# A change to a kernel

A Trainium2 kernel in Tile. Each change is traced through the code before it is run; then its result is given, and at the end why.

## The inputs

From the reference program:

~~~python
D_MODEL = 1024
BATCH = 1
SEQ = 256
DEPTH = 2
POOL_WINDOWS = (2, 4, 8, 16)
N_POOL_GROUPS = len(POOL_WINDOWS)
POOL_WIDTH = D_MODEL // 2
POOL_GROUP = POOL_WIDTH // N_POOL_GROUPS
RET_HEADS = 4
RET_QK_DIM = 64
RET_V_DIM = 128
RET_WIDTH = RET_HEADS * RET_V_DIM
RET_CHUNK = 128
ROPE_BASE = 10000.0
AB_SPLITS = (POOL_WIDTH,
             POOL_WIDTH + RET_HEADS * RET_QK_DIM,
             POOL_WIDTH + 2 * RET_HEADS * RET_QK_DIM,
             POOL_WIDTH + 2 * RET_HEADS * RET_QK_DIM + RET_WIDTH)
AB_IN = POOL_WIDTH + 2 * RET_HEADS * RET_QK_DIM + 2 * RET_WIDTH
AB_OUT_IN = POOL_WIDTH + RET_WIDTH
HGRN_HEADS = 8
HGRN_EXPAND = 128
HGRN_FDIM = HGRN_HEADS * HGRN_EXPAND
HGRN_V_DIM = D_MODEL // HGRN_HEADS
HGRN_CHUNK = 32
C_SPLITS = (HGRN_FDIM, 2 * HGRN_FDIM, 2 * HGRN_FDIM + D_MODEL)
C_IN = 2 * HGRN_FDIM + 2 * D_MODEL
PEER_HEADS = 8
PEER_NKEYS = 128
PEER_EXPERTS = PEER_NKEYS * PEER_NKEYS
PEER_KEY_DIM = 256
PEER_HALF = PEER_KEY_DIM // 2
def setup_inputs(seed=0):
    out = dict(first_inputs(seed))
    for name, value in second_inputs(seed + 1).items():
        if name != "x":
            out[name + "_2"] = value
    return out
def setup_inputs(seed=0):
    import zlib
    import numpy as np
    out = dict(_drawn_inputs(seed))
    spreads = {}
    factors = {'pool_scale': 3.306, 'ret_norm_g': 3.698, 'hgrn_norm_g': 4.118}
    for name, (base, spread) in spreads.items():
        noise = np.random.default_rng([zlib.crc32(name.encode()), seed]).standard_normal(out[name].shape)
        drawn = base * np.exp(spread * noise) if base else spread * noise
        out[name] = jnp.asarray(drawn.astype(out[name].dtype))
    for name, factor in factors.items():
        out[name] = (out[name] * factor).astype(out[name].dtype)
    return out
~~~

## The kernel

This version passes the check below. Parts that the changes do not touch are left out, as marked.

~~~python
import math
from contextlib import ExitStack, nullcontext
import numpy as np
import concourse.bass as bass
import concourse.tile as tile
from concourse import mybir
from concourse.masks import make_identity
from concourse._compat import with_exitstack
F32 = mybir.dt.float32
F32R = mybir.dt.float32r
F16 = mybir.dt.float16
U32 = mybir.dt.uint32
# ... lines 13 to 15 left out
P = 128
T = 256
NT = 2
D = 1024
KT = D // P
META = 16
L = META + T
# ... lines 23 to 27 left out
EPS = 1e-6
LOWEST = -3.0e38
TG = 8
GSCALE = 1024.0
# ... lines 32 to 38 stand in the diff
class Kern:
    def __init__(self, ctx, tc, a):
        self.tc, self.nc, self.a = tc, tc.nc, a
        pool = lambda name, bufs, **kw: ctx.enter_context(tc.tile_pool(name=name, bufs=bufs, **kw))
        self.const = pool("const", 1)
        self.slots = pool("slots", 4)
        self.ring = pool("ring", 2)
        self.xt = pool("xt", 1)
        self.res = pool("res", 1)
        self.ohp = pool("ohp", 2)
        self.small = pool("small", 2)
        self.dram = pool("dram", 2, space=bass.MemoryType.DRAM)
        self.pacc = pool("pacc", 4, space=bass.MemoryType.PSUM)
        self.pmm = pool("pmm", 4, space=bass.MemoryType.PSUM)
        self.queue = []
        nc = self.nc
        self.ident = self.const.tile([P, P], F32, name="ident")
        make_identity(nc, self.ident)
        self.eps_ln = self.const.tile([P, 1], F32, name="eps_ln")
        nc.vector.memset(self.eps_ln, LN_EPS)
        self.eps_rms = self.const.tile([P, 1], F32, name="eps_rms")
        nc.vector.memset(self.eps_rms, EPS)
# ... lines 61 to 68 left out
    def mm(self):
        return self.pmm.tile([P, 512], F32, tag="mm", name="mm")
    def acc(self):
        return [self.pacc.tile([P, 512], F32, tag="acc", name="acc") for _ in range(2)]
    def slot(self):
        return Carve(self.slots.tile([P, 8192], F32, tag="slot", name="slot"))
    def xsplit_tiles(self):
        xh = self.xt.tile([P, KT, L], F32R, tag="xh", name="xh")
        xl = self.xt.tile([P, KT, L], F32R, tag="xl", name="xl")
        return xh, xl
    def tick(self):
        for g in list(self.queue):
            if next(g, self) is self:
                self.queue.remove(g)
    def drain(self):
        while self.queue:
            self.tick()
# ... lines 86 to 99 left out
    def behind(self, ins):
        return self.tc.issue_after(ins.ins) if ins is not None else nullcontext()
# ... lines 102 to 107 left out
    def split(self, hi, lo, src, scale=None):
        nc = self.nc
        if scale is None:
            self.last_copy = nc.scalar.copy(hi, src)
            return nc.vector.tensor_sub(lo, src, hi)
        else:
            nc.scalar.activation(hi, src, AF.Copy, scale=scale)
            return nc.vector.scalar_tensor_tensor(lo, src, scale, hi.bitcast(F32), op0=ALU.mult, op1=ALU.subtract)
    def feed(self, plan):
        self.pool_every = 0
        def pieces():
            n = 0
            for dram, ends in plan:
                for c in range(dram.shape[0]):
                    r = self.ring.tile([P, 1024], F32, tag="raw", name="raw", bufs=4)
                    i = c - (dram.shape[0] - TAIL)
                    if ends and i >= 0:
                        if i == 0:
                            tail = self.slot().take([TAIL, 2, 1024]).bitcast(F32R)
                        hi, lo = tail[:, i, 0], tail[:, i, 1]
                    else:
                        hi = self.ring.tile([P, 1024], F32R, tag="hi", name="hi", bufs=3)
                        lo = self.ring.tile([P, 1024], F32R, tag="lo", name="lo", bufs=3)
                    self.last_load = self.nc.sync.dma_start(out=r, in_=dram[c])
                    n += 1
                    if self.pool_every and n % self.pool_every == 0:
                        self.nc.scalar.copy(hi, r)
                        self.nc.gpsimd.tensor_sub(lo, r, hi)
                    else:
                        self.last = self.split(hi, lo, r)
                        self.last_hi = self.last_copy
                    yield hi, lo
        self.pieces = pieces()
        self.ahead = []
    def look(self, n, after=None):
        with ExitStack() as st:
            if after is not None:
                st.enter_context(self.tc.issue_after(after.ins))
            while len(self.ahead) < n:
                self.ahead.append(next(self.pieces, None))
    def wsplit(self, k=None):
        self.look(3)
        t = self.ahead.pop(0)
        return t if k is None else tuple(x.rearrange("p (k n) -> p k n", k=k) for x in t)
    def to_dmajor(self, xh, xl, src, off, rows, scale_cols=None):
        nc = self.nc
        n = src.shape[-1] // P
        per = min(512 // rows, n)
        last = None
        for k0 in range(0, n, per):
            ps = self.mm()
            m = min(per, n - k0)
            for i in range(m):
                k = k0 + i
                nc.tensor.transpose(ps[:, i * rows:(i + 1) * rows], src[:, k * P:(k + 1) * P],
                                    self.ident[:rows, :rows])
            if scale_cols is None:
                v = ps[:, :m * rows].rearrange("p (k t) -> p k t", k=m)
                last = self.split(xh[:, k0:k0 + m, off:off + rows], xl[:, k0:k0 + m, off:off + rows], v)
            else:
                for i in range(m):
                    k = k0 + i
                    last = self.split(xh[:, k, off:off + rows], xl[:, k, off:off + rows],
                                      ps[:, i * rows:(i + 1) * rows], scale=scale_cols[:, k:k + 1])
        return last
    def mm3(self, out, lhs, rhs, first, last):
        (ah, al), (bh, bl) = lhs, rhs
        nc = self.nc
        nc.tensor.matmul(out, ah, bh, start=first, stop=False)
        nc.tensor.matmul(out, ah, bl, start=False, stop=False)
        return nc.tensor.matmul(out, al, bh, start=False, stop=last)
    def bcast_row(self, out, dram_row):
        self.nc.sync.dma_start(out=out, in_=dram_row.partition_broadcast(P))
    def rstd(self, out, var, eps, scale=1.0):
        nc = self.nc
        self.last_sqrt = nc.scalar.activation(out, var, AF.Sqrt, bias=eps[:out.shape[0]], scale=scale)
# ... lines 184 to 194 left out
        return mv
    def scale_rows(self, y, src, tb, scale, row, op):
        nc = self.nc
        if tb:
# ... lines 199 to 212 stand in the diff
            hv = h[:, tb, HALVES[i]]
            nc.vector.scalar_tensor_tensor(hv, hv, ALPHA, pre[tb][i], op0=ALU.mult, op1=ALU.add)
            return nc.vector.bn_stats(out=st[tb][:, i], in_=hv)
        def scale(tb):
            mv = self.small.tile([P, 2], F32, name="mv")
            rs = self.small.tile([P, 1], F32, name="rs")
            nc.vector.bn_aggr(out=mv, in_=st[tb].rearrange("p a b -> p (a b)"))
            self.last_sqrt = nc.scalar.activation(rs, mv[:, 1:2], AF.Sqrt, bias=self.eps_ln)
            last = None
            for i, e in enumerate(HALVES):
                hv = h[:, tb, e]
                with self.behind(last if tb else None):
                    nc.vector.scalar_tensor_tensor(hv, hv, mv[:, 0:1], gb[:, 0, e], op0=ALU.subtract, op1=ALU.mult)
                if i == 0:
                    nc.vector.reciprocal(rs, rs)
                last = self.scale_rows(hv, hv, tb, rs, gb[:, 1, e], ALU.add)
            return last
        with self.tc.high_priority(URGENT):
            for i in range(2):
                add(0, i)
# ... lines 233 to 246 stand in the diff
            nc.scalar.activation(n[:, tb, e], h[:, tb, e], AF.Square, accum_out=ss[:, i:i + 1])
# ... lines 248 to 253 stand in the diff
    def rms_scale(self, src, rows=P):
        nc = self.nc
        mv = self.moments(src, rows)
        rs = self.small.tile([P, 1], F32, name="rs")
        nc.vector.scalar_tensor_tensor(rs[:rows], mv[:rows, 0:1], mv[:rows, 0:1], mv[:rows, 1:2],
                                       op0=ALU.mult, op1=ALU.add)
        self.rstd(rs[:rows], rs[:rows], self.eps_rms)
        return rs
    def load_rows(self, w, *rows):
        t = w.take([len(rows), D])
        for i, r in enumerate(rows):
            self.bcast_row(t[:, i], r)
        return t
    def spill(self, h):
        d = self.dram.tile([P, NT, D], F32, tag="h", name="hd")
        self.nc.gpsimd.dma_start(out=d, in_=h)
        return d
    def reload(self, w, d):
# ... lines 272 to 313 stand in the diff
            hi, lo = self.wsplit(4)
            for tb in range(NT):
                t = slice(META + tb * P, META + (tb + 1) * P)
                for i in range(4):
                    k = kk + i
                    self.mm3(ps[tb], (xh[:, k, t], xl[:, k, t]), (hi[:, i], lo[:, i]), k == 0, k == KT - 1)
            self.tick()
        return ps
    def proj_dm(self, xh, xl, off):
        hi, lo = self.wsplit(KT)
        ps = self.mm()[:, :L - off]
        for k in range(KT):
            self.mm3(ps, (hi[:, k], lo[:, k]), (xh[:, k, off:], xl[:, k, off:]), k == 0, k == KT - 1)
        self.tick()
        return ps
    def out_rows(self, n, y, accs, after=lambda k: None):
        def row(yk, w, tb, m, k):
            t, e = slice(tb * P, (tb + 1) * P), slice(m * 512, (m + 1) * 512)
            return self.mm3(accs[tb][m], (yk[0][:, t], yk[1][:, t]), (w[0][:, e], w[1][:, e]), k == 0, k == n - 1)
        nxt = y(0)
        for k in range(n - TAIL):
            cur, nxt = nxt, y(k + 1)
            w = self.wsplit()
            for tb in range(NT):
                for m in range(2):
                    row(cur, w, tb, m, k)
            self.tick()
            after(k)
        ys = [nxt] + [y(k) for k in range(n - TAIL + 1, n)]
        self.look(TAIL + NEXT)
        ws = [self.ahead.pop(0) for _ in range(TAIL)]
        for tb in range(NT):
# ... lines 346 to 352 stand in the diff
        keysT = ks.take([HEADS, 2, P])
        nc.sync.dma_start(out=keysT, in_=keys)
        qsb = [ks.take([2, T]) for _ in range(2)]
# ... lines 356 to 359 left out
        S = sc.take([HEADS, NT, 2, P])
        V = sc.take([NT, HEADS, 2, TOPK])
        I = sc.take([NT, HEADS, 2, TOPK]).bitcast(U32)
# ... lines 363 to 379 left out
        def abreast(gens):
            while gens:
                for g in list(gens):
                    c = next(g, self)
                    if c is self:
# ... lines 385 to 396 left out
        def finish(tb):
# ... lines 398 to 409 left out
            for p in range(2):
                e4 = eqt.rearrange("p (h s) k -> p h s k", h=HEADS)
                for i in range(2):
# ... lines 413 to 420 left out
                    nc.vector.tensor_reduce(out=f[:, p, s].unsqueeze(2), in_=eqt[:, s], axis=AX, op=ALU.add)
                    yield 1150
            nc.vector.tensor_reduce(out=sm, in_=g, axis=AX, op=ALU.add)
# ... lines 424 to 428 left out
            ps = self.mm()
            for i in range(3):
                nc.tensor.transpose(ps[:, i * P:(i + 1) * P], f[:, i], self.ident)
            c = slice(tb * P, (tb + 1) * P)
            twice = lambda v: v.unsqueeze(2).to_broadcast([P, P, 2])
            for i in range(2):
                nc.scalar.copy(trs[:, i, c], twice(ps[:, i * P:(i + 1) * P]))
# ... lines 436 to 446 left out
        def similar(h, q):
            qs = qsb[h % 2]
            for i in range(2):
                nc.scalar.copy(qs[:, i], q[i])
            yield
            s = self.mm().rearrange("p (t i n) -> p t i n", t=NT, i=2)
# ... lines 453 to 455 left out
            nc.scalar.copy(S[:, h], s)
            ready.append(h)
        def product():
            ps = self.mm().rearrange("p (i t) -> p i t", i=2)
            for i in range(2):
                hi, lo = self.wsplit(KT)
                for k in range(KT):
                    self.mm3(ps[:, i], (hi[:, k], lo[:, k]), (xh[:, k, META:], xl[:, k, META:]), k == 0, k == KT - 1)
                self.tick()
            return ps
# ... lines 466 to 472 stand in the diff
            self.queue.append(similar(h, q))
        act = [None] * 4
        half = NCHUNK // 2
# ... lines 476 to 487 left out
        def onehots(hf, tg):
            ts = slice(tg * TG, (tg + 1) * TG)
            oh2 = self.ohp.tile([P, TG, P], F16, tag="oh2", name="oh2")
            g = self.ohp.tile([P, TG, 2, 64], F16, tag="g", name="g")
            hi, lo = paired(g[:, :, 0]), paired(g[:, :, 1])
            nc.vector.tensor_tensor(hi, columns_of(hf * 64, (hf + 1) * 64), each(0, ts, 64), op=ALU.is_equal)
            nc.vector.tensor_tensor(paired(oh2), columns_of(0, P), each(1, ts, P), op=ALU.is_equal)
            nc.vector.tensor_tensor(lo, hi, each(3, ts, 64), op=ALU.mult)
            nc.vector.tensor_tensor(hi, hi, each(2, ts, 64), op=ALU.mult)
            return ts, oh2, g
        def apply(hf, ts, oh2, g):
            G = self.mm().rearrange("p (t j) -> p t j", t=TG)
# ... lines 500 to 502 left out
            for q in range(2):
                v = act[2 * hf + q][:, :, ts].rearrange("p j t -> p t j")
                nc.vector.scalar_tensor_tensor(v, G[:, :, q * 32:(q + 1) * 32], 1.0 / GSCALE, v,
                                               op0=ALU.mult, op1=ALU.mult)
        def gates(hf):
            last = None
            for tg in range(T // TG + 1):
                cur = onehots(hf, tg) if tg < T // TG else None
                yield 1700
                if last:
                    apply(hf, *last)
                    yield 700
                last = cur
        def coef(e):
# ... lines 517 to 519 left out
            self.split(ch, cl, act[q][:, j])
# ... lines 521 to 524 left out
        self.queue.append(self.paced(gates(0), BG_GATE))
# ... lines 526 to 528 left out
        self.queue.append(self.paced(gates(1), BG_GATE))
        accs = [self.acc() for _ in range(NT)]
        def after(e):
            if e == NCHUNK - 3:
                self.drain()
            if e == 40:
                self.queue.append(self.later(late(accs)))
            if e == 2 * NCHUNK - 8:
# ... lines 537 to 543 stand in the diff
        qk = A.take([2, NT, 256])
        v = A.take([NT, 512])
        sg = A.take([NT, 512])
        rot = A.take([2, NT, 64])
# ... lines 548 to 555 left out
        col = B.take([KT])
        yt = Y.take([2, KT, T]).bitcast(F32R)
# ... lines 558 to 569 left out
        def retention():
            for i in range(2):
# ... lines 572 to 574 left out
                for hp in range(2):
                    pt = self.mm()[:64].rearrange("p (h t) -> p h t", h=2)
                    for h in range(2):
                        for tb in range(NT):
                            s = (2 * hp + h) * 64
                            nc.tensor.transpose(pt[:, h, tb * P:(tb + 1) * P], qk[:, i, tb, s:s + 64], self.ident)
                    nc.scalar.copy(qT[:64, i, 2 * hp:2 * hp + 2], pt)
            yield
            for h in range(4):
                ps = self.mm()
# ... lines 585 to 593 left out
            oa = self.acc()
            for tb in range(NT):
                o = oa[tb]
                for h in range(4):
                    e = slice(h * P, (h + 1) * P)
# ... lines 599 to 606 left out
                rs = self.small.tile([P, 4, 1], F32, name="hrs")
# ... lines 608 to 611 left out
                self.rstd(rs, mv[:, :, 1:2], self.eps_ln)
                for h in range(4):
                    e = slice(h * P, (h + 1) * P)
                    nc.vector.tensor_scalar(yb[:, tb, e], o[:, e], mv[:, h, 0:1], rs[:, h],
                                            op0=ALU.subtract, op1=ALU.mult)
        def pooling():
# ... lines 618 to 620 left out
            for g in range(4):
                p = self.mm()[:, :T]
                nc.tensor.matmul(p, u[:, 0, g * P:(g + 1) * P], band[:, g, :T], start=True, stop=False)
                nc.tensor.matmul(p[:, P:], u[:, 1, g * P:(g + 1) * P], band[:, g, T:], start=False, stop=True)
                nc.scalar.copy(pT[:, g], p)
                if g % 2:
                    yield
            for g in range(4):
                ps = self.mm()[:, :T]
                nc.tensor.matmul(ps, pw[:, g], pT[:, g], start=True, stop=True)
# ... lines 631 to 637 stand in the diff
                    rotate(qk[:, c, tb], ps[tb], tb)
                elif c < 4:
                    nc.scalar.copy(v[:, tb, half], ps[tb])
                elif c < 6:
                    nc.scalar.copy(u[:, tb, half], ps[tb])
                else:
                    nc.scalar.activation(sg[:, tb, half], ps[tb], AF.Silu)
            done.append(c)
            for t, n in {1: [(dec, "c_dec")], 3: [(band, "c_band")], 4: [(pw, "pool_w"), (col, "ab_col")]}.get(c, ()):
                with self.behind(self.last_load):
                    nc.sync.dma_start(out=t, in_=a[n])
        self.drain()
        accs = [self.acc() for _ in range(NT)]
        for tb in range(NT):
            nc.vector.tensor_mul(yb[:, tb], yb[:, tb], sg[:, tb])
        def after(k):
            if k == 0:
                for tb in range(NT):
                    self.to_dmajor(yt[:, 0, 4:], yt[:, 1, 4:], yb[:, tb], tb * P, P, scale_cols=col[:, 4:])
                self.preload_sqrt()
        self.out_rows(KT, lambda k: (yt[:, 0, k], yt[:, 1, k]), accs, after)
        return accs
    def lower_bounds(self, lo_b):
        nc = self.nc
        c = self.small.tile([P, 4, KT], F32, name="lbc", bufs=1)
# ... lines 663 to 676 left out
        nc.vector.tensor_sub(m, m, c[:, 0])
        nc.vector.tensor_scalar(c[:, 3], m, -1.0, 1.0, op0=ALU.mult, op1=ALU.add)
        yield
        d = self.dram.tile([2, D], F32, tag="lb", name="lb")
# ... lines 681 to 687 stand in the diff
        v = A.take([NT, D])
        f = A.take([NT, D])
        ktok = A.take([NT, D])
        logf = A.take([NT, D])
# ... lines 692 to 699 left out
        col = S.take([KT])
# ... lines 701 to 704 left out
        nc.scalar.dma_start(out=col, in_=a["c_col"])
# ... lines 706 to 711 left out
        os = [self.acc() for _ in range(NT)]
        def decays():
# ... lines 714 to 718 left out
            for c in range(4):
                ps = self.mm().rearrange("p (h t) -> p h t", h=2)
                for i in range(2):
                    for tb in range(NT):
                        e = slice((2 * c + i) * P, (2 * c + i + 1) * P)
                        nc.tensor.matmul(ps[:, i, tb * P:(tb + 1) * P], logf[:, tb, e], ble, start=True, stop=True)
                nc.scalar.activation(eb[:, 2 * c:2 * c + 2], ps, AF.Exp)
                nc.scalar.activation(kin[:, 2 * c:2 * c + 2], ps, AF.Exp, scale=-1.0)
                m, tb = divmod(c, 2)
                n = slice(m * 512, (m + 1) * 512)
                ps = self.mm()
# ... lines 730 to 741 left out
        def states(hd):
# ... lines 743 to 748 left out
            for tb in range(NT):
                kv = self.mm().rearrange("p (j e) -> p j e", j=4)
                nc.tensor.matmul(kv, kout[:, tb, e], vm[:, tb], start=True, stop=True)
                yield
                for j in range(4):
                    n = 4 * tb + j
                    if n == 0:
                        nc.scalar.copy(st[:, hd, 0], kv[:, j])
                    elif n < 7:
                        nc.vector.scalar_tensor_tensor(st[:, hd, n], st[:, hd, n - 1],
                                                       eb[:, hd, 32 * n + 31:32 * n + 32], kv[:, j],
                                                       op0=ALU.mult, op1=ALU.add)
        def attend(hd):
            e = slice(hd * P, (hd + 1) * P)
            ps = self.mm()[:, :T].rearrange("p (b t) -> p b t", b=NT)
            for tb in range(NT):
                t = slice(tb * P, (tb + 1) * P)
# ... lines 766 to 769 left out
            for tb in range(NT):
                o = os[tb][hd // 4]
                e4 = slice(hd % 4 * P, (hd % 4 + 1) * P)
                nc.tensor.matmul(o[:, e4], sc[:, tb], v[:, tb, e], start=True, stop=False, skip_group_check=True)
                for j in range(4):
                    n = 4 * tb + j
                    if n:
                        nc.tensor.matmul(o[32 * j:32 * j + 32, e4], qin[:, hd, 32 * n:32 * n + 32], st[:, hd, n - 1],
                                         start=False, stop=True, skip_group_check=True, tile_position=(0, 32 * j))
# ... lines 779 to 790 left out
        def attend_lane(odd):
            for hd in range(odd, HEADS, 2):
                while got["q"] <= hd or got.get(("s", hd % 2), 0) <= hd or got.get("k", 0) <= hd // 2:
                    yield
# ... lines 795 to 801 stand in the diff
                nc.scalar.activation(ft, ps[tb], AF.Sigmoid)
                nc.vector.tensor_mul(ft, ft, lo_b[:, 1, n])
                nc.vector.tensor_add(ft, ft, lo_b[:, 0, n])
                nc.vector.tensor_scalar(ktok[:, tb, n], ft, -1.0, 1.0, op0=ALU.mult, op1=ALU.add)
            got["f"] += 1
        for c in range(4):
            ps = self.proj_tok(xh, xl)
            n = slice(c * 256, (c + 1) * 256)
            for tb in range(NT):
                nc.scalar.copy(v[:, tb, n], ps[tb])
            got["i"] += 1
        for hd in range(HEADS):
            ps = self.proj_dm(xh, xl, META)
# ... lines 815 to 817 left out
        for c in range(4):
            ps = self.proj_tok(xh, xl)
            n = slice(c * 256, (c + 1) * 256)
# ... lines 821 to 823 left out
        yh, yl = self.xsplit_tiles()
        nc.vector.tensor_mul(ss, mv[:, :, :, 0:1], mv[:, :, :, 0:1])
        nc.vector.tensor_add(ss, ss, mv[:, :, :, 1:2])
        self.rstd(ss, ss, self.eps_ln, scale=1.0)
        def y(hd):
            e = slice(hd * P, (hd + 1) * P)
            ps = self.mm()[:, :T]
            for tb in range(NT):
                nc.vector.scalar_tensor_tensor(sg[:, tb, e], os[tb][hd // 4][:, hd % 4 * P:(hd % 4 + 1) * P], ss[:, tb, hd], sg[:, tb, e],
                                               op0=ALU.mult, op1=ALU.mult)
                nc.tensor.transpose(ps[:, tb * P:(tb + 1) * P], sg[:, tb, e], self.ident)
            self.split(yh[:, hd, META:], yl[:, hd, META:], ps, scale=col[:, hd:hd + 1])
        for hd in range(HEADS):
            y(hd)
# ... lines 838 to 844 stand in the diff
        xs = A.take([NT, 1536])
        xdt = A.take([NT, 1536])
        xd0 = A.take([1536])
# ... lines 848 to 851 left out
        Bd = C.take([G, L])
        Cd = C.take([G, L])
# ... lines 854 to 858 left out
        col = C.take([12])
        cvr = [E.take([L]) for _ in range(2)]
        xst = [E.take([L]) for _ in range(2)]
# ... lines 862 to 865 left out
        row = E.take([3, H])
# ... lines 867 to 873 left out
        wdt = E.take([KT, H])
        wdt2 = [self.ring.tile([P, T], F32R, tag=t, name=t, bufs=4)[:, :KT * H].rearrange("p (k n) -> p k n", k=KT)
                for t in ("ch", "cl")]
        scx = E.take([4, L])
        dtd = E.take([L])
        for t, n in ((tri, "c_tri"), (cw, "conv_w"), (sw, "conv_sc"), (col, "ssd_col"), (wdt, "w_dt")):
            nc.scalar.dma_start(out=t, in_=a[n])
        for i, n in enumerate(("dt_bias_2", "a_log_2", "d_skip_2")):
            self.bcast_row(row[:, i], a[n][0])
# ... lines 883 to 885 left out
        sl = [slice(0, META), slice(META, META + P), slice(META + P, L)]
        rows = [META, P, P]
        got = {"x": 0, "dt": 0, "z": 0, "u0": 0, "u1": 0, "s": 0}
        def steps():
            self.split(*wdt2, wdt)
# ... lines 891 to 942 left out
        def turn(m, x):
            yield
            pt = self.mm()
            for tb in range(NT):
                nc.tensor.transpose(pt[:, tb * P:(tb + 1) * P], x[:, sl[1 + tb]], self.ident)
            nc.tensor.transpose(pt[:META, T:T + P], x[:, :META], self.ident)
            ptv = pt[:, :T].rearrange("p (b c) -> p b c", b=NT)
            if m < 4:
                e = slice(m * P, (m + 1) * P)
                nc.scalar.copy(Bt[:, 1:, e], ptv)
                nc.scalar.copy(Bt[:META, 0, e], pt[:META, T:T + P])
            else:
                e = slice((m - 8) * P, (m - 7) * P)
                nc.scalar.copy(xs[:, :, e], ptv)
                nc.scalar.copy(xsm[:META, e], pt[:META, T:T + P])
                got["x"] += 1
# ... lines 959 to 1018 left out
        rs = self.small.tile([P, NT, G, 1], F32, name="grs", bufs=1)
        mv = self.small.tile([P, NT, G, 2], F32, name="gmv", bufs=1)
        st = self.small.tile([P, NT, G, 6], F32, name="gst", bufs=1)
        def close_lane():
            for g in range(G):
                e = slice(g * W, (g + 1) * W)
# ... lines 1025 to 1031 left out
                r, m0, m1 = rs[:, :, g], mv[:, :, g, 0:1], mv[:, :, g, 1:2]
                nc.vector.tensor_mul(r, m0, m0)
                nc.vector.tensor_add(r, r, m1)
                nc.scalar.activation(r, r, AF.Sqrt, bias=self.eps_rms)
                nc.vector.reciprocal(r, r)
                for tb in range(NT):
                    nc.vector.tensor_scalar_mul(y[:, tb, e], y[:, tb, e], rs[:, tb, g])
# ... lines 1039 to 1045 stand in the diff
            ps = self.proj_dm(xh, xl, 0) if m > 1 else first[m]
            cv = cvr[m % 2]
            nc.scalar.activation(cv, ps, AF.Identity, scale=cw[:, m, 3:4], bias=cw[:, m, 4:5])
            for j in range(1, 4):
                nc.vector.scalar_tensor_tensor(cv[:, j:], ps[:, :L - j], cw[:, m, 3 - j:4 - j], cv[:, j:],
                                               op0=ALU.mult, op1=ALU.add)
            x = Cd[:, m - 4] if 4 <= m < 8 else Bd[:, m] if m < 4 else xst[m % 2]
            nc.scalar.activation(x, cv, AF.Silu)
            if m < 4 or m >= 8:
                self.queue.insert(0, turn(m, x))
        for j in range(4):
            nc.scalar.copy(scx[:, j], self.proj_dm(xh, xl, 0))
        for j in range(4):
            nc.vector.tensor_mul(scx[:, j], self.proj_dm(xh, xl, 0), scx[:, j])
        for j in range(4):
            ps = self.proj_dm(xh, xl, META)
            cv = cvr[j % 2][:, META:]
            nc.vector.tensor_scalar_mul(cv, scx[:, j, META:], sw[:, j, 2:3])
            for w in range(2):
                nc.vector.scalar_tensor_tensor(cv, scx[:, j, META - 2 + w:L - 2 + w], sw[:, j, w:w + 1], cv,
                                               op0=ALU.mult, op1=ALU.add)
            nc.vector.tensor_mul(scx[:, j, META:], ps, cv)
        for c in range(6):
            ps = self.proj_tok(xh, xl)
# ... lines 1070 to 1072 left out
        while got["u1"] < G or got["u0"] < G:
            self.tick()
        accs = [self.acc() for _ in range(NT)]
        yh, yl = self.xsplit_tiles()
        for tb in range(NT):
            self.to_dmajor(yh, yl, y[:, tb, :D], META + tb * P, P, scale_cols=col)
        self.drain()
        yt = self.slot().take([2, KT, T]).bitcast(F32R)
        def after(k):
            if k == 0:
                for tb in range(NT):
                    self.to_dmajor(yt[:, 0], yt[:, 1], y[:, tb, D:], tb * P, P, scale_cols=col[:, 8:])
                for j in range(4):
                    self.split(yt[:, 0, 4 + j], yt[:, 1, 4 + j], scx[:, j, META:])
                self.preload_sqrt()
# ... lines 1088 to 1093 stand in the diff
    def take(self, shape):
        n = math.prod(shape)
        assert self.at + n <= 8192, (self.at, n)
        v = self.t[:, self.at:self.at + n]
        self.at += n
        if len(shape) == 1:
            return v
        names = "abcd"[:len(shape)]
        pat = f"p ({' '.join(names)}) -> p {' '.join(names)}"
        return v.rearrange(pat, **dict(zip(names, shape)))
def cols_k(w):
    n = w.shape[1] // P
    return np.ascontiguousarray(w.reshape(KT, P, n, P).transpose(2, 1, 0, 3)).reshape(n, P, D)
# ... lines 1107 to 1113 left out
def shape_constants():
# ... lines 1115 to 1125 left out
    for w in (2, 4, 8, 16):
        s, u = t[:, None], t[None, :]
        m = np.where((u >= s) & (u - s < w), 1.0 / np.minimum(u + 1, w), 0.0) - (u == s)
        band.append(np.concatenate([m[:P], m[P:, P:]], axis=1))
    same = i[:, None] // 32 == i[None, :] // 32
# ... lines 1131 to 1141 left out
def columns(x):
    return np.ascontiguousarray(x.reshape(-1, P).T)
def layouts(i):
# ... lines 1145 to 1149 left out
    z, xbc, dt, sc = np.split(w, [1536, 4096, 4120], axis=1)
    scb, scc, scx = np.split(sc, 3, axis=1)
# ... lines 1152 to 1155 left out
    out.update(
# ... lines 1157 to 1159 left out
        ab_col=columns(cat([i["pool_scale"][0], i["ret_norm_g"][0]])),
        ab_out=rows_k(i["ab_w_out"][0]),
        c_fi=halves_k(c[:, 1024:3072]),
        c_q=cols_k(c[:, :1024]),
        c_g=halves_k(c[:, 3072:]),
        hgrn_lb=i["hgrn_lb"],
        c_col=columns(i["hgrn_norm_g"][0]),
# ... lines 1167 to 1173 stand in the diff
        conv_w=np.ascontiguousarray(cw.reshape(5, 20, P).transpose(2, 1, 0)),
        conv_sc=np.ascontiguousarray(i["conv_sc_w_2"][0].reshape(3, 4, P).transpose(2, 1, 0)),
        dt_bias_2=i["dt_bias_2"], a_log_2=i["a_log_2"], d_skip_2=i["d_skip_2"],
        ssd_col=columns(i["ssd_norm_w_2"][0]),
# ... lines 1178 to 1181 left out
    tabs.append((i["w_q_2"][0], i["sub_keys_2"][0], i["expert_u_2"][0], i["expert_v_2"][0]))
    for l, (wq, keys, u, v) in enumerate(tabs):
        out[f"wq{l}"], out[f"keys{l}"] = cols_k(wq), keys_t(keys)
        out[f"ut{l}"], out[f"vt{l}"] = cols_k(u.T), rows_k(v)
    return out
PLAN = ("ab_in ab_out wq0 ut0 vt0 c_fi c_q c_g c_out wq1 ut1 vt1 ssd_in ssd_z ssd_out wq2 ut2 vt2").split()
ENDS = ("ab_out", "vt0", "c_out", "vt1", "ssd_out", "vt2")
@with_exitstack
def build(ctx, tc, a, out):
    nc = tc.nc
# ... lines 1192 to 1207 stand in the diff
        for _ in range(10):
            yield
# ... lines 1210 to 1218 stand in the diff
        w = kept["w"] = K.slot()
        kept["gb"] = K.load_rows(w, a["ln_g"][0, 1], a["ln_b"][0, 1])
# ... lines 1221 to 1241 stand in the diff
        nc.scalar.dma_start(out=mt[:META], in_=a["meta"])
        kept["h"] = K.reload(w, hd)
        yield
        yield
        rs = K.rms_scale(mt[:META], META)
        nc.vector.scalar_tensor_tensor(mt[:META], mt[:META], rs[:META], row[:META, 0], op0=ALU.mult, op1=ALU.mult)
        yield
        ps = K.mm()
# ... lines 1250 to 1288 stand in the diff
    import concourse.bacc as bacc
    from concourse.bass_utils import run_bass_kernel_spmd
    nc = bacc.Bacc("TRN2", target_bir_lowering=False, num_devices=1)
# ... lines 1292 to 1299 left out
~~~

## The check

Each version is built for the chip and then run in the instruction-level simulator with its race detector on. The run must end, and the outputs must be finite and agree with the reference within bounds. A version can fail by a data race, a semaphore race, a deadlock, NaN or inf, wrong values, a read of memory that it has not written, or a refusal by the build. The simulator fills memory that was never written with NaN and refuses most reads of bytes that still belong to an earlier tile. Tile gives a tile its slot at its first write; tiles of one tag take their slots in the order in which the code first writes them, while other ready work may be reordered; a deadlock over slots is found when the kernel is built.

## Change 1, to the kernel above

~~~diff
--- before.py
+++ after.py
@@ -32,7 +32,7 @@
 URGENT = 400
 POOL_EVERY = 3
 TAIL = 4
-NEXT = 1
+NEXT = 2
 BG_TOP = 1250
 BG_GATE = 1250
 HALVES = slice(0, 512), slice(512, 1024)
@@ -199,14 +199,34 @@
             return nc.vector.scalar_tensor_tensor(y, src, scale, row, op0=ALU.mult, op1=op)
         nc.scalar.mul(y, src, scale)
         return nc.gpsimd.tensor_tensor(y, y, row, op=op)
-    def turn(self, x, n, after):
-        for tb in range(NT):
-            with self.behind(after), self.behind(self.last_sqrt), self.behind(self.last_mm):
-                for i, e in enumerate(HALVES):
-                    last = self.to_dmajor(x[0][:, 4 * i:], x[1][:, 4 * i:], n[:, tb, e], META + tb * P, P)
-        self.look(3, last)
+    def hi_half(self, x, n, tb, cols=None):
+        nc = self.nc
+        todo = []
+        t = slice(META + tb * P, META + (tb + 1) * P)
+        for i in range(2):
+            ps = self.mm() if tb else self.pacc.tile([P, 512], F32, tag="acc", name="acc")
+            for k in range(4):
+                nc.tensor.transpose(ps[:, k * P:(k + 1) * P], n[:, (4 * i + k) * P:(4 * i + k + 1) * P], self.ident)
+            k4 = slice(4 * i, 4 * i + 4)
+            if cols is None:
+                v = ps.rearrange("p (k t) -> p k t", k=4)
+                self.last_copy = nc.scalar.copy(x[0][:, k4, t], v)
+                todo.append((x[1][:, k4, t], v, x[0][:, k4, t], None))
+                continue
+            for k in range(4):
+                v, c = ps[:, k * P:(k + 1) * P], cols[:, 4 * i + k][:, None]
+                self.last_copy = nc.scalar.activation(x[0][:, 4 * i + k, t], v, AF.Copy, scale=c)
+                todo.append((x[1][:, 4 * i + k, t], v, x[0][:, 4 * i + k, t], c))
+        return todo
+    def lo_half(self, todo):
+        nc = self.nc
+        for lo, v, hi, c in todo:
+            if c is None:
+                last = nc.vector.tensor_sub(lo, v, hi)
+            else:
+                last = nc.vector.scalar_tensor_tensor(lo, v, c, hi.bitcast(F32), op0=ALU.mult, op1=ALU.subtract)
         return last
-    def layer_norm(self, h, pre, gb, x, then=None, n=None):
+    def layer_norm(self, h, pre, gb, x, begin, rms=None):
         nc = self.nc
         st = [self.small.tile([P, 2, 6], F32, name="st") for _ in range(NT)]
         def add(tb, i):
@@ -233,14 +253,30 @@
             scale(0)
             for i in range(2):
                 first = add(1, i)
-            if then:
+            if rms:
                 with self.behind(first):
-                    then(0)
-            last = scale(1)
-            if then:
-                last = then(1)
-            return self.turn(x, h if n is None else n, last)
-    def rms_norm(self, h, row, n, tb):
+                    self.rms_norm(h, rms[0], 0)
+                scale(1)
+                last = self.rms_norm(h, rms[0], 1)
+                return self.enter(x, rms[0], last, begin, rms[1])
+            with self.behind(self.last_mm):
+                todo = self.hi_half(x, h[:, 0], 0)
+            begin.early()
+            with self.behind(self.last_copy):
+                last = scale(1)
+            return self.close(x, h, todo, last, begin)
+    def enter(self, x, n, last, begin, cols):
+        with self.behind(self.last_sqrt), self.behind(self.last_mm):
+            todo = self.hi_half(x, n[:, 0], 0, cols)
+        begin.early()
+        return self.close(x, n, todo, last, begin, cols)
+    def close(self, x, n, todo, last, begin, cols=None):
+        with self.behind(last), self.behind(self.last_sqrt), self.behind(begin.last):
+            self.lo_half(todo)
+            last = self.lo_half(self.hi_half(x, n[:, 1], 1, cols))
+        self.look(3, last)
+        return last
+    def rms(self, h, n, tb):
         nc = self.nc
         ss = self.small.tile([P, 2], F32, name="ss2")
         for i, e in enumerate(HALVES):
@@ -248,6 +284,18 @@
         rs = self.small.tile([P, 1], F32, name="rs")
         nc.vector.tensor_add(rs, ss[:, 0:1], ss[:, 1:2])
         self.rstd(rs, rs, self.eps_rms, scale=1.0 / D)
+        return rs
+    def rms_norm(self, h, n, tb):
+        nc = self.nc
+        rs = self.rms(h, n, tb)
+        for e in HALVES:
+            if tb:
+                last = nc.vector.tensor_scalar_mul(n[:, tb, e], h[:, tb, e], rs)
+            else:
+                last = nc.scalar.mul(n[:, tb, e], h[:, tb, e], rs)
+        return last
+    def rms_rows(self, h, row, n, tb):
+        rs = self.rms(h, n, tb)
         for e in HALVES:
             last = self.scale_rows(n[:, tb, e], h[:, tb, e], tb, rs, row[:, e], ALU.mult)
         return last
@@ -272,42 +320,6 @@
         h = w.take([NT, D])
         self.nc.gpsimd.dma_start(out=h, in_=d)
         return h
-    def opening(self, groups):
-        n = [len(g[1]) for g in groups]
-        at = [0] * len(groups)
-        for part in range(3):
-            for i, (out, terms) in enumerate(groups):
-                for a, b, p in terms:
-                    if p == part:
-                        self.nc.tensor.matmul(out, a, b, start=at[i] == 0, stop=at[i] == n[i] - 1)
-                        at[i] += 1
-    def first_tok(self, xh, xl):
-        ps = [self.mm()[:, :256] for _ in range(NT)]
-        ws = [self.wsplit(4) for _ in range(2)]
-        groups = []
-        for tb in range(NT):
-            t = slice(META + tb * P, META + (tb + 1) * P)
-            terms = []
-            for k in range(KT):
-                hi, lo = (w[:, k % 4] for w in ws[k // 4])
-                terms += [(xh[:, k, t], hi, 0), (xl[:, k, t], hi, 1), (xh[:, k, t], lo, 2)]
-            groups.append((ps[tb], terms))
-        self.opening(groups)
-        self.tick()
-        self.tick()
-        return ps
-    def first_dm(self, xh, xl, off):
-        groups = []
-        for _ in range(2):
-            hi, lo = self.wsplit(KT)
-            terms = []
-            for k in range(KT):
-                terms += [(hi[:, k], xh[:, k, off:], 0), (hi[:, k], xl[:, k, off:], 1), (lo[:, k], xh[:, k, off:], 2)]
-            groups.append((self.mm()[:, :L - off], terms))
-        self.opening(groups)
-        self.tick()
-        self.tick()
-        return [g[0] for g in groups]
     def proj_tok(self, xh, xl):
         ps = [self.mm()[:, :256] for _ in range(NT)]
         for kk in range(0, KT, 4):
@@ -346,7 +358,7 @@
             for m in range(2):
                 for i in range(TAIL):
                     self.last_mm = row(ys[i], ws[i], tb, m, n - TAIL + i)
-    def peer(self, xh, xl, keys, late):
+    def peer(self, xh, xl, begin, keys, late):
         nc = self.nc
         ks = self.slot()
         sc = self.slot()
@@ -466,7 +478,7 @@
         self.queue.append(self.paced(retrieval(), BG_TOP))
         for h in range(HEADS):
             if h == 0:
-                q = self.first_dm(xh, xl, META)
+                q = begin.rest()
             else:
                 q = product()
                 q = [q[:, 0], q[:, 1]]
@@ -537,7 +549,7 @@
                 self.preload_sqrt()
         self.out_rows(2 * NCHUNK, coef, accs, after)
         return accs
-    def mixer_ab(self, xh, xl):
+    def mixer_ab(self, xh, xl, begin):
         nc, a = self.nc, self.a
         A, B, Y = self.slot(), self.slot(), self.slot()
         u = A.take([NT, 512])
@@ -631,7 +643,7 @@
                 self.split(yt[:, 0, g], yt[:, 1, g], ps, scale=col[:, g:g + 1])
         self.queue += [retention(), pooling()]
         for c in range(8):
-            ps = self.proj_tok(xh, xl) if c else self.first_tok(xh, xl)
+            ps = self.proj_tok(xh, xl) if c else begin.rest()
             for tb in range(NT):
                 half = slice((c % 2) * 256, (c % 2 + 1) * 256)
                 if c < 2:
@@ -681,7 +693,7 @@
         nc.gpsimd.dma_start(out=d.rearrange("i (p k) -> p i k", p=P), in_=c[:, 2:4])
         for i in range(2):
             self.bcast_row(lo_b[:, i], d[i])
-    def mixer_c(self, xh, xl, lo_b, w):
+    def mixer_c(self, xh, xl, begin, lo_b, w):
         nc, a = self.nc, self.a
         A, C, S = self.slot(), self.slot(), self.slot()
         v4 = w.take([2, NT, 4, P])
@@ -795,7 +807,7 @@
                 yield from attend(hd)
         self.queue += [decays(), state_lane(0), state_lane(1), attend_lane(0), attend_lane(1)]
         for c in range(4):
-            ps = self.proj_tok(xh, xl) if c else self.first_tok(xh, xl)
+            ps = self.proj_tok(xh, xl) if c else begin.rest()
             n = slice(c * 256, (c + 1) * 256)
             for tb in range(NT):
                 ft = f[:, tb, n]
@@ -838,7 +850,7 @@
         accs = [self.acc() for _ in range(NT)]
         self.out_rows(KT, lambda k: (yh[:, k, META:], yl[:, k, META:]), accs)
         return accs
-    def mixer_ssd(self, xh, xl):
+    def mixer_ssd(self, xh, xl, begin):
         nc, a = self.nc, self.a
         H, G, W = 24, 4, 384
         A, B, C, E = self.slot(), self.slot(), self.slot(), self.slot()
@@ -1039,7 +1051,7 @@
                 yield
         self.queue += [self.later(steps()), prepare_lane(), lane(0), lane(1), close_lane()]
         self.pool_every = POOL_EVERY
-        first = self.first_dm(xh, xl, 0)
+        first = begin.rest()
         for m in range(20):
             if m == 17:
                 self.pool_every = 0
@@ -1088,6 +1100,45 @@
         self.out_rows(2 * KT, lambda k: (yh[:, k, META:], yl[:, k, META:]) if k < KT else (yt[:, 0, k - KT], yt[:, 1, k - KT]),
                       accs, after)
         return accs
+class Begin:
+    def __init__(self, k, x, off=None):
+        self.k, self.x, self.off = k, x, off
+    def early(self):
+        k = self.k
+        self.ws = [k.wsplit(4 if self.off is None else KT) for _ in range(2)]
+        n = 256 if self.off is None else L - self.off
+        self.ps = [k.mm()[:, :n] for _ in range(2)]
+        self.opened = set()
+        self.block(0)
+    def mm(self, i, out, a, b, last=False):
+        self.last = self.k.nc.tensor.matmul(out, a, b, start=i not in self.opened, stop=last, skip_group_check=True)
+        self.opened.add(i)
+    def block(self, tb):
+        xh = self.x[0]
+        t = slice(META + tb * P, META + (tb + 1) * P)
+        for part in range(2):
+            for c in range(KT):
+                if self.off is None:
+                    self.mm(tb, self.ps[tb], xh[:, c, t], self.ws[c // 4][part][:, c % 4])
+                    continue
+                t = slice(META + P, L) if tb else slice(self.off, META + P)
+                o = slice(t.start - self.off, t.stop - self.off)
+                for i in range(2):
+                    self.mm(i, self.ps[i][:, o], self.ws[i][part][:, c], xh[:, c, t])
+    def rest(self):
+        k, xl = self.k, self.x[1]
+        self.block(1)
+        for i in range(2):
+            for c in range(KT):
+                end = c == KT - 1
+                if self.off is None:
+                    t = slice(META + i * P, META + (i + 1) * P)
+                    self.mm(i, self.ps[i], xl[:, c, t], self.ws[c // 4][0][:, c % 4], end)
+                else:
+                    self.mm(i, self.ps[i], self.ws[i][0][:, c], xl[:, c, self.off:], end)
+        k.tick()
+        k.tick()
+        return self.ps
 class Carve:
     def __init__(self, t):
         self.t, self.at = t, 0
@@ -1167,7 +1218,7 @@
         c_out=rows_k(i["c_w_out"][0]),
         ln_g=i["ln_g"], ln_b=i["ln_b"],
         meta=i["meta_tokens_2"],
-        g_mix_2=i["g_mix_2"], g_ffn_2=i["g_ffn_2"],
+        g_mix_2=i["g_mix_2"], mix_col=columns(i["g_mix_2"][0]), ffn_col=columns(i["g_ffn_2"][0]),
         ssd_in=cols_k(cat([xbc[:, order], scc, scx, scb], axis=1)),
         ssd_z=halves_k(z),
         w_dt=np.ascontiguousarray(dt.reshape(KT, P, 24).transpose(1, 0, 2)),
@@ -1192,16 +1243,15 @@
     K = Kern(ctx, tc, a)
     w = K.slot()
     h = w.take([NT, D])
+    K.feed([(a[n], n in ENDS) for n in PLAN])
+    x = K.xsplit_tiles()
+    begin = Begin(K, x)
     for tb in range(NT):
-        for i in range(2):
-            e = slice(i * 512, (i + 1) * 512)
+        for e in HALVES:
             nc.sync.dma_start(out=h[:, tb, e], in_=a["x"][tb * P:(tb + 1) * P, e])
-    x = K.xsplit_tiles()
-    K.to_dmajor(*x, h[:, 0], META, P)
-    K.feed([(a[n], n in ENDS) for n in PLAN])
-    with K.behind(K.last_copy):
-        K.look(2)
-    K.to_dmajor(*x, h[:, 1], META + P, P)
+        K.lo_half(K.hi_half(x, h[:, tb], tb))
+        if tb == 0:
+            begin.early()
     K.tables()
     gb = w.take([2, D])
     def rows():
@@ -1210,9 +1260,10 @@
         for i, n in enumerate(("ln_g", "ln_b")):
             K.bcast_row(gb[:, i], a[n][0, 0])
     K.queue.append(K.later(rows()))
-    pre = K.mixer_ab(*x)
+    pre = K.mixer_ab(*x, begin)
     x = K.xsplit_tiles()
-    K.layer_norm(h, pre, gb, x)
+    begin = Begin(K, x, META)
+    K.layer_norm(h, pre, gb, x, begin)
     hd = K.spill(h)
     kept = {}
     def before_c(accs):
@@ -1221,21 +1272,25 @@
         kept["lb"] = w.take([2, D])
         kept["h"] = K.reload(w, hd)
         yield from K.lower_bounds(kept["lb"])
-    pre = K.peer(*x, a["keys0"], before_c)
+    pre = K.peer(*x, begin, a["keys0"], before_c)
     w, h = kept["w"], kept["h"]
     x = K.xsplit_tiles()
-    K.layer_norm(h, pre, kept["gb"], x)
-    pre = K.mixer_c(*x, kept["lb"], w)
+    begin = Begin(K, x)
+    K.layer_norm(h, pre, kept["gb"], x, begin)
+    pre = K.mixer_c(*x, begin, kept["lb"], w)
     gb = kept["gb"]
     for i, n in enumerate(("ln_g", "ln_b")):
         K.bcast_row(gb[:, i], a[n][1, 0])
     x = K.xsplit_tiles()
-    K.layer_norm(h, pre, gb, x)
+    begin = Begin(K, x, META)
+    K.layer_norm(h, pre, gb, x, begin)
     hd = K.spill(h)
     def before_ssd(accs):
         w = kept["w"] = K.slot()
         kept["gb"] = K.load_rows(w, a["ln_g"][1, 1], a["ln_b"][1, 1])
-        row = kept["row"] = K.load_rows(w, a["g_mix_2"][0])
+        row = K.load_rows(w, a["g_mix_2"][0])
+        kept["col"] = w.take([KT])
+        nc.scalar.dma_start(out=kept["col"], in_=a["mix_col"])
         mt = kept["n"] = w.take([NT, D])
         mt = mt[:, 0]
         mT = kept["mT"] = w.take([KT, META])
@@ -1250,39 +1305,41 @@
         for k in range(KT):
             nc.tensor.transpose(ps[:, k * META:(k + 1) * META], mt[:META, k * P:(k + 1) * P], K.ident[:META, :META])
         nc.scalar.copy(mT, ps[:, :KT * META].rearrange("p (k t) -> p k t", k=KT))
-    pre = K.peer(*x, a["keys1"], before_ssd)
+    pre = K.peer(*x, begin, a["keys1"], before_ssd)
     h = kept["h"]
     x = K.xsplit_tiles()
     n = kept["n"]
-    last = K.layer_norm(h, pre, kept["gb"], x, then=lambda tb: K.rms_norm(h, kept["row"][:, 0], n, tb), n=n)
-    with K.behind(last), K.behind(K.last_copy):
-        K.split(x[0][:, :, :META], x[1][:, :, :META], kept["mT"])
+    K.split(x[0][:, :, :META], x[1][:, :, :META], kept["mT"])
+    begin = Begin(K, x, 0)
+    K.layer_norm(h, pre, kept["gb"], x, begin, (n, kept["col"]))
     hd = K.spill(h)
-    pre = K.mixer_ssd(*x)
+    pre = K.mixer_ssd(*x, begin)
     w = K.slot()
-    row = K.load_rows(w, a["g_ffn_2"][0])
+    col = w.take([KT])
+    nc.sync.dma_start(out=col, in_=a["ffn_col"])
     h = K.reload(w, hd)
     n = w.take([NT, D])
     x = K.xsplit_tiles()
+    begin = Begin(K, x, META)
     with tc.high_priority(URGENT):
         for tb in range(NT):
             for i, e in enumerate(HALVES):
                 nc.vector.tensor_add(h[:, tb, e], h[:, tb, e], pre[tb][i])
-            last = K.rms_norm(h, row[:, 0], n, tb)
-        K.turn(x, n, last)
+            last = K.rms_norm(h, n, tb)
+        K.enter(x, n, last, begin, col)
     hd = K.spill(h)
     def before_end(accs):
         w = kept["w"] = K.slot()
         kept["row"] = K.load_rows(w, a["g_final_2"])
         kept["h"] = K.reload(w, hd)
         yield
-    pre = K.peer(*x, a["keys2"], before_end)
+    pre = K.peer(*x, begin, a["keys2"], before_end)
     h, row = kept["h"], kept["row"]
     n = kept["w"].take([NT, D])
     for tb in range(NT):
         for i, e in enumerate(HALVES):
             nc.vector.tensor_add(h[:, tb, e], h[:, tb, e], pre[tb][i])
-        K.rms_norm(h, row[:, 0], n, tb)
+        K.rms_rows(h, row[:, 0], n, tb)
         for e in HALVES:
             nc.sync.dma_start(out=out[tb * P:(tb + 1) * P, e], in_=n[:, tb, e])
 def kernel(**inputs):
~~~

### Trace

1. The diff, hunk by hunk.
 - `NEXT` 1→2: ring pieces prefetched at the end of `out_rows`.
 - `turn` becomes `hi_half` and `lo_half`: transposes into tag "acc" for block 0 and "mm" for block 1, with ScalarE writing `xh` and VectorE writing `xl`.
 - `layer_norm` gains `begin` and `rms`; `enter` and `close` are new.
 - `rms_norm` is divided into `rms`, `rms_norm` and `rms_rows`.
 - `opening`, `first_tok` and `first_dm` go. Class `Begin` replaces them: two "mm" banks, two ring pieces.
 - The four mixers call `begin.rest()`.
 - New inputs `mix_col` and `ffn_col` are [128, 8].
 - `build` is rewired; the meta split moves ahead of `layer_norm`.

2. PSUM banks. `pacc` has 4 and `pmm` 4, one bank each. `pre` holds all four "acc" slots. `hi_half(…, 0)` takes two "acc" tiles, in the slots of `pre[0][0]` and `pre[0][1]`, last read by `add(0, i)`, which is emitted earlier and needs nothing later. `early` takes two "mm" tiles and `hi_half(…, 1)` two more: four of four, and no tick runs between. Block 1's pair is freed by `lo_half`. This closes.

3. Written bits in `Begin`. With `off=None`, `ps[0]` starts in `block(0)` and `ps[1]` in `block(1)`, each with `start` on its first matmul only. With `off=META`, `start` comes once per bank, on columns 0:128; columns 128:256 are first written by `block(1)` with `start=False`. Do those add to stale data? The Trainium skill on PSUM states that a `first_mm` matmul clears the bits of the whole 2 KiB bank over the quadrants it writes. M is 128, so all four quadrants are clear and the later columns overwrite. The sums are hi·xh, lo·xh and hi·xl, the same three as before. With `off=0` the columns are 0:144 and 144:272, and 0 is not `None`. Closes.

4. Reads of `xh` in `early`. `block(0)` reads tokens of block 0, written by `hi_half(…, 0)`. With `off=0` it also reads columns 0:16, written by `K.split(x[0][:, :, :META], …)`, now emitted before. `xl` is read only in `rest`, after both `lo_half` calls are emitted. `kept["col"]` is loaded from `mix_col` before use. No unwritten read.

5. Ring slots. "hi" has `bufs=3`, "lo" 3, "raw" 4. At the end of `mixer_ab`, `self.look(TAIL + NEXT)` fills `ahead` to 6 and four pops leave 2: `wq0` pieces A and B. `early` calls `wsplit` twice. The first does `look(3)`: piece C is made and A popped. The second does `look(3)` again: piece D is made and B popped. A, B, C fill the three "hi" slots, so D's `nc.scalar.copy(hi, src)` takes A's slot and must wait for A's release. A is `self.ws[0]`, read by `block(0)` and again in `rest` by `block(1)` and the xl loop. So D's copy comes after `rest`'s matmuls. The removed `first_dm` had the same fourth piece; what matters is whether something needed by `rest` is placed behind D's copy.

6. What is placed behind it? In `layer_norm` without `rms`:
 `todo = self.hi_half(x, h[:, 0], 0)`
 `begin.early()`
 `with self.behind(self.last_copy): last = scale(1)`
 `hi_half` sets `self.last_copy` to the second copy into `xh`. Does `early` leave it alone? `wsplit` → `look` → `pieces` → `self.last = self.split(hi, lo, r)`, and `split` with `scale is None` does `self.last_copy = nc.scalar.copy(hi, src)`. The branch that skips `split` needs `pool_every`, which is 0 from `feed` on until `mixer_ssd`. C's copy, then D's, replace the value. `self.block(0)` sets only `begin.last`. So `last_copy` at the `with` is D's copy.

7. Does `scale(1)` issue anything on that engine? `issue_after` adds an edge from each instruction of the block on the ScalarE. `scale(1)` holds `nc.scalar.activation(rs, mv[:, 1:2], AF.Sqrt, …)`. For `tb=1`, `scale_rows` uses the vector branch, so the Sqrt is the ScalarE instruction seen there. The Sqrt is therefore behind D's copy.

8. The cycle, by hand, in the first `layer_norm`:
 - Sqrt of block 1 after D's copy (the edge).
 - D's copy after the release of A's "hi" slot.
 - A's release after `rest`'s matmuls, `block(1)` included.
 - `block(1)` after `xh` columns of block 1, from `hi_half(x, n[:, 1], 1)`.
 - Those transposes after `h[:, 1]`, written by `scale_rows(hv, hv, 1, rs, …)`.
 - `scale_rows` after `reciprocal(rs, rs)`, which is after that Sqrt.
 Could D land in another slot? The tag's first writes go in code order with 3 buffers, and A, B, C all precede D. B and C do not help either: D takes the first freed slot, but B is `ws[1]`, also read in `rest`, and C is consumed by `product` after `rest`. All three slots stay held. Could reordering help? The edge forbids it on every schedule.

9. Other entries. At the start, `K.lo_half(K.hi_half(x, h[:, 1], 1))` follows `early` with no `behind`, so D's copy may simply come later: no cycle. In the `rms` path and `enter`, `scale(1)` and the sqrts are emitted before `early`, and `close` stands behind `last`, `last_sqrt` and `begin.last`, none of which is a piece's copy: no cycle. `self.look(3, last)` in `close` adds nothing unless `ahead` is below 3; it holds 2 (C, D), so a fifth piece is made, behind `last`, after everything needed. The second and third plain `layer_norm` calls have the same cycle as the first.

10. Operands. `tensor_sub(lo, v, hi)` has one PSUM input; `scalar_tensor_tensor(lo, v, c, …)` likewise, with `c` a [P, 1] SBUF column. Legal.

11. Weighing. Data order, written bits and shapes close. The one certain fault is step 8: `self.last_copy` is overwritten by the prefetch inside `begin.early()`, and block 1's Sqrt is tied behind a copy whose ring slot is freed only by matmuls that need that Sqrt. It is met in the first `layer_norm`, on every schedule, and is a deadlock over slots that the build should find.

Verdict before the run: it deadlocks (chance of passing: 5 in 100).

### Result

The version deadlocked.

~~~text
DeadlockException: Deadlock detected!
Tile hi_1017 (needed by I-1020, InstTensorCopy from kernel.py::111) is waiting for a slot of tag 'hi' (without tag= or offset=, a tile's tag is its name) of pool 'ring' (bufs=3); all of that tag's slots are held by hi_1011, hi_916, hi_922.
Tile raw_1243 (needed by I-1246, InstDMACopy from kernel.py::131) is waiting for a slot of tag 'raw' (without tag= or offset=, a tile's tag is its name) of pool 'ring' (bufs=4); all of that tag's slots are held by raw_1016, raw_1081, raw_1168, raw_1205.
If the tiles on a line above must be live at the same time, raise bufs= for their tag or give some of them another tag.
  line 1353, in kernel: with tile.TileContext(nc) as tc:
~~~

## Trying a fix

Steps 6 to 8 found it: `hi_1017` is piece D, its copy I-1020 waits, and `hi_916`, `hi_922`, `hi_1011` are A, B, C. `raw_1243` waits downstream, since `raw_1016` stays held by D. A repair must keep the copy into `xh` across `begin.early()`.

~~~diff
--- before.py
+++ after.py
@@ -262,6 +262,7 @@
             with self.behind(self.last_mm):
                 todo = self.hi_half(x, h[:, 0], 0)
+            copied = self.last_copy
             begin.early()
-            with self.behind(self.last_copy):
+            with self.behind(copied):
                 last = scale(1)
             return self.close(x, h, todo, last, begin)
~~~

`copied` is the second ScalarE copy of block 0 into `xh`. It needs only block 0's rows, a freed "acc" bank and the old `xh` released, so block 1's Sqrt can follow it and D can wait for `rest`. All three plain `layer_norm` calls share the line; `enter` and `close` take no piece's copy. No tile is added. The remaining risk is a fault the deadlock hid in `Begin` or the meta split, whose data order and written bits closed in the trace. Chance of passing: 83 in 100.

The patched version passed the check.

The pass confirms that nothing `copied` waits on needs block 1's Sqrt, and that the deadlock hid no second fault that the check reports; the patched version was not run on a chip. The list of what `copied` needs was not complete: its transposes are also tied behind `self.last_mm`, the last matmul of the part before, which needs nothing of this `layer_norm`. The patch cures the fault and gives up nothing of the change. "A repair must keep the copy into `xh`" is too strong: dropping that edge would also open the circle. `hi_half` could instead return its copy. `NEXT = 2` was not tested alone.

## Why change 1 failed

An ordering edge binds to the instruction that the attribute names when the block is entered. If that instruction waits for a ring slot, everything tied behind it waits for the slot too, so the work that frees the slot must need none of it. This follows from `issue_after` in `behind` and from the slots of tag "hi". Before the change, `turn` made its pieces with `self.look(3, last)` only after both blocks' Sqrts and transposes were issued, and its edges named no piece's copy.

On a chip. The build stops while the instructions are being ordered, so no program exists and nothing reaches a chip.

The trace in hindsight. Steps 5 to 8 decided it: the fourth piece, the overwritten `last_copy`, the edge on the Sqrt, and the circle through `rest`. One remark in step 9 is false: the fifth piece is not wholly behind `last`. `issue_after` adds edges only on the engine of `last`, the VectorE, so only the piece's subtraction is tied, not its load or its ScalarE copy. The verdict does not rest on that remark.

The pass bears out step 9 on the start, the `rms` path and `enter`: all three build without a cycle, each with a fourth piece made in `early`. It also bears out steps 2, 3, 4 and 10 on banks, written bits, reads and operands. Step 9's claim that the second and third plain `layer_norm` calls would lock the same way was never run by itself, since the one patched line serves all three calls.

To carry over. When a change puts a prefetch between setting a "last instruction" attribute and using it for an ordering edge, check whether the prefetch rewrites that attribute. If it does, check whether the newly named instruction waits for a slot that is freed only by the ordered work or by work that needs it.
